# A change to a kernel

A Trainium2 kernel in raw Bass. Each change is traced through the code before it is run; then its result is given, and at the end why.

## The inputs

From the reference program:

~~~python
D_MODEL = 1024
BATCH = 1
SEQ = 128
DEPTH = 2
DEC_BATCH = 1
DEC_SEQ = 256
PAST_LEN = 128
GRID_W = 64
N_EVEN = (DEPTH + 1) // 2
N_ODD = DEPTH // 2
H_RET = 4
RET_DK = 128
RET_DV = 128
RET_W = H_RET * RET_DV
RET_CHUNK = 128
H_DIFF = 4
DIFF_QK = 64
DIFF_V = 128
DIFF_W = H_DIFF * DIFF_V
Q_BLOCK = 128
ROPE_BASE = 10000.0
HY_BANDS = 16
HY_EMB = 1 + 2 * HY_BANDS
HY_FH = 64
HY_DECAY_TARGET = 1e-2
HY_FAST = 0.3
HY_SLOW = 1.5
HY_SHIFT = 0.05
N_EXPERTS = 16
N_GROUPS = 4
TOP_K = 2
D_FF_EXPERT = 512
ALPHA = (2 * DEPTH) ** 0.25
BETA = (8 * DEPTH) ** -0.25
LN_EPS = 1e-5
kernel_name = 'hybrid_retention_diffattn_hyena_moe_diffusion_step'
~~~

The reference program's inputs, by name, type and shape:

~~~text
x_prompt: float32 [1, 128, 1024]
x_sample: float32 [1, 256, 1024]
cache_diff_k: float32 [1, 1, 128, 4, 128]
cache_diff_v: float32 [1, 1, 128, 4, 128]
state_ret_fwd: float32 [1, 1, 4, 128, 128]
state_ret_bwd: float32 [1, 1, 4, 128, 128]
c: float32 [1, 1024]
c_ctx: float32 [1024]
ada_w: float32 [2, 1024, 6144]
ada_b: float32 [2, 6144]
ln_w: float32 [2, 2, 1024]
ln_b: float32 [2, 2, 1024]
ev_w_in: float32 [1, 1024, 3584]
ev_w_out: float32 [1, 1024, 1024]
ret_decay_fwd: float32 [1, 4]
ret_decay_bwd: float32 [1, 4]
ret_gn_w: float32 [1, 512]
diff_lambda: float32 [1, 4, 64]
diff_subln_w: float32 [1, 128]
hy_w_in: float32 [1, 1024, 3072]
hy_conv_w: float32 [1, 3, 3072]
hy_conv_b: float32 [1, 3072]
hy_ffn_w1: float32 [1, 33, 64]
hy_ffn_b1: float32 [1, 64]
hy_ffn_w2: float32 [1, 64, 64]
hy_ffn_b2: float32 [1, 64]
hy_ffn_w3: float32 [1, 64, 2048]
hy_freq: float32 [1, 64]
hy_filter_bias: float32 [1, 1024]
hy_w_out: float32 [1, 1024, 1024]
router_w: float32 [1024, 16]
router_bias: float32 [16]
moe_w_gate: float32 [2, 16, 1024, 512]
moe_w_up: float32 [2, 16, 1024, 512]
moe_w_down: float32 [2, 16, 512, 1024]
~~~

## The kernel

This version passes the check below. Parts that the changes do not touch are left out, as marked.

~~~python
import math
from contextlib import ExitStack
import concourse.bass as bass
from concourse import mybir
import numpy as np
F32 = mybir.dt.float32
I32 = mybir.dt.int32
ACT = mybir.ActivationFunctionType
ALU = mybir.AluOpType
AX = mybir.AxisListType.X
P = 128
D = 1024
KT = D // P
NT = 3
T = NT * P
# ... lines 16 to 18 left out
NE = 16
# ... lines 20 to 27 left out
ALPHA = 4 ** 0.25
EPS = 1e-5
LAM_INIT = 0.8 - 0.6 * math.exp(0.0)
QK_SCALE = 64 ** -0.5
# ... lines 32 to 39 left out
ADA_ORDER = [(0, 0), (0, 1), (0, 3), (0, 2), (0, 4), (0, 5), (1, 0), (1, 1), (1, 2), (1, 3), (1, 4), (1, 5)]
# ... lines 41 to 54 left out
def ring_slots():
# ... lines 56 to 58 left out
    held, full, before = [None] * MOE_RING, [], []
    for n, slot in enumerate(slots):
        seen[slot] += 1
        full.append(16 * seen[slot])
        before.append(held[slot])
# ... lines 64 to 71 stand in the diff
    0, 128, 256, 384, 512, 640, 768, 1024, 1280, 1408)
M_N = 1536
# ... lines 74 to 85 left out
def constants():
    i = np.arange(P)
    keep = np.zeros((P, K_N))
# ... lines 89 to 91 left out
    keep[:, K_KEYG:K_KEYG + NG] = NG - np.arange(NG)
    keep[:, K_KEYE:K_KEYE + NE] = NE - np.arange(NE)
    n_ctx, n_smp = 2 * CTX - 1, 2 * (T - CTX) - 1
    keep[:, K_WF] = np.where(i == 0, 1, 2) / n_ctx
    keep[:, K_WF + 1] = np.where(i == 0, 1, 2) / n_smp
    keep[:, K_WF + 2] = 2 / n_smp
# ... lines 98 to 103 stand in the diff
    scale = P ** -0.5
    mix[:, M_RELF:M_RELF + P] = np.maximum(rel, 0)
    mix[:, M_RELB:M_RELB + P] = np.maximum(-rel, 0)
    mix[:, M_MF:M_MF + P] = (rel >= 0) * scale
    mix[:, M_MB:M_MB + P] = (rel <= 0) * scale
# ... lines 109 to 141 left out
def trunk_program(nc, a, out):
    ctx = ExitStack()
    with ctx:
        def sb(name, shape, dt=F32):
            return ctx.enter_context(nc.sbuf_tensor(name, shape, dt))
        def sem(name):
            return ctx.enter_context(nc.semaphore(name))
        ring = sb("ring", [P, RING, CHUNK])
        x = sb("x", [P, NT, D])
# ... lines 151 to 157 stand in the diff
        order = sb("order", [1, NE], I32)
        ada_bias = sb("ada_bias", [P, 512])
        bank = [ctx.enter_context(nc.psum_tensor(f"bank{i}", [P, 512], F32))[:, :] for i in range(8)]
        slots = nc.dram_tensor("slot_rows", [(MAX_BLOCKS + 4) * BLK, D], F32).ap()
        gates = nc.dram_tensor("gate_rows", [2, 2, 2, D], F32).ap()
        def at(off, *dims, rows=P, src=arena):
            n = math.prod(dims)
            v = src[0:rows, off:off + n]
            if len(dims) == 2:
                return v.rearrange("p (a b) -> p a b", b=dims[1])
            if len(dims) == 3:
                return v.rearrange("p (a b c) -> p a b c", b=dims[1], c=dims[2])
            return v
        top = [0]
        def tiny(*dims, rows=P):
            off = top[0]
            top[0] += math.prod(dims)
            return at(off, *dims, rows=rows, src=small)
        ident = keep[:, K_ID:K_ID + P]
        tri = keep[:, K_TRI:K_TRI + P]
# ... lines 178 to 184 stand in the diff
        gn_w = tiny(512)
        lam_in = tiny(4, 64)
        subln = tiny(P)
        decay = tiny(2 * H)
        lg = tiny(2 * H)
# ... lines 190 to 193 left out
        stats = tiny(NT, 12)
        mv = tiny(NT, 2)
        sd = tiny(NT)
        rstd = tiny(NT)
# ... lines 198 to 204 left out
        QR, KR, VR, GR, QD, KD, VD = range(EV_CHUNKS)
# ... lines 206 to 216 left out
        zeros = at(18432, D, rows=BLK)
        decay_bwd = s1[:, 0]
        qrT = at(0, H, T, src=hf)
        krT = at(1536, H, T, src=hf)
        rope_tmp = at(0, 512, src=xf)
# ... lines 222 to 230 stand in the diff
        silu_g = at(3840, FT, BLK)
        act_rows = at(3968, FT, BLK)
# ... lines 233 to 236 left out
        picked = at(8192, NT, 2, D)
        x0T = at(0, KT, T)
# ... lines 239 to 245 left out
        vT = at(15360, 2, T)
        dft = at(17408, DFT_N)
        feat = at(18688, T, rows=EMB)
        arg = at(16384, T, rows=FH)
        turns = at(16768, T, rows=FH)
# ... lines 251 to 258 stand in the diff
        score, sel, selm, eq, oh0, oh1, mask, soff = [rt(k, NT, NE) for k in range(8)]
        hi2, lo2 = rt(8, NT * NG, 2), rt(9, NT * NG, 2)
        m1, m2, gs, pen = [at(R0 + 480 + 12 * k, NT * NG) for k in range(4)]
        rmx = at(R0 + 528, NT)
        nblk, base, blk, weight, rank, places = [at(R0 + 540 + 16 * k, n) for k, n in enumerate((NE, NE, NE, NE, SORTED, NE))]
# ... lines 264 to 268 left out
        wsel = tiny(3, NT)
        mx = tiny(12, 2)
        nmx = tiny(12, 2)
        ssum = tiny(12, 2)
        rsum = tiny(12, 2)
        hstat = tiny(H, 6)
        hmv = tiny(NT, H, 2)
        hsd_ = tiny(NT, H)
# ... lines 277 to 283 stand in the diff
        mixc_in, ck_in = sem("mixc_in"), sem("ck_in")
        act_chain, dve_chain = sem("act_chain"), sem("dve_chain")
        cond_act, condT_mm, condT_rdy = sem("cond_act"), sem("condT_mm"), sem("condT_ready")
        ada_mm, mod_row, modT_mm, modT_rdy = sem("ada_mm"), sem("mod_row"), sem("modT_mm"), sem("modT_ready")
        gate_out = [sem(f"gate_out{n}") for n in range(4)]
        xT_mm, hT_act, hT_dve = sem("xT_mm"), sem("hT_act"), sem("hT_dve")
        lg_rdy, tab_act, tab_dve = sem("lg_ready"), sem("tab_act"), sem("tab_dve")
        proj_mm, proj_act, proj_dve = sem("proj_mm"), sem("proj_act"), sem("proj_dve")
        qkT_mm, qkT_act, qkT_dve = sem("qkT_mm"), sem("qkT_act"), sem("qkT_dve")
        rsc_mm, rsc_dve, kz_dve, kv_mm, kv_act, kv_dve = [sem(n) for n in (
            "rsc_mm", "rsc_dve", "kz_dve", "kv_mm", "kv_act", "kv_dve")]
        ret_mm, ret_var, ret_sd, ret_dve = [sem(n) for n in ("ret_mm", "ret_var", "ret_sd", "ret_dve")]
        dsc_mm, dmax, dexp, dcomb, daT_mm, daT, dpv_mm = [sem(n) for n in (
            "dsc_mm", "dmax", "dexp", "dcomb", "daT_mm", "daT", "dpv_mm")]
        att_ss, att_sd, att_dve = sem("att_ss"), sem("att_sd"), sem("att_dve")
        cT_mm, cT_act, cT_dve = sem("cT_mm"), sem("cT_act"), sem("cT_dve")
        mix_mm = [sem("mix_mm0"), sem("mix_mm1")]
# ... lines 301 to 306 stand in the diff
        MS = [{n: sem(f"{n}_{layer}") for n in (
            "row_in0", "row_in1", "row_rdy", "rowT_mm", "rowT", "gu_mm", "silu", "gated", "act", "down_mm", "evac_dve", "evac_act",
            "stored0", "stored1")} for layer in range(2)]
        fmm, farg, fsin = sem("filter_mm"), sem("filter_arg"), sem("filter_sin")
        hyc_mm, hyc = sem("hycols_mm"), sem("hycols")
        hy_mm, hy_act, hy_dve = sem("hy_mm"), sem("hy_act"), sem("hy_dve")
        taps_in = [sem("taps_in0"), sem("taps_in1")]
        dft_in = sem("dft_in")
        tap_mm, tap_dve, sp_mm, sp_act, ut_mm, ut_act, us_mm, us_dve, inv_mm, inv_dve = [sem(n) for n in (
            "tap_mm", "tap_dve", "spec_mm", "spec_act", "ut_mm", "ut_act", "us_mm", "us_dve", "inv_mm", "inv_dve")]
        lnrow_in = sem("lnrow_in")
        gathered = [sem(f"gathered{t}") for t in range(NT)]
        out_done = sem("out_done")
        idle_set = sem("idle_set")
        router_in = sem("router_in")
        first_in = sem("first_in")
        x_out = sem("x_out")
        OUT_DMAS = 4
# ... lines 325 to 328 left out
        def chunk_at(*what):
            return BEFORE.index(what) if what in BEFORE else HYBRID1 + BETWEEN.index(what)
# ... lines 331 to 333 left out
        def used(n):
            name, layer, c = chunk_of(n)
            if name == "ada":
                return ada_mm, ADA_ORDER.index((layer, c // 2)) + 1
            if name == "ev_in":
# ... lines 339 to 345 stand in the diff
            s = SLOT[n]
            return ring[:, s, :] if s < RING else at(SPARE + (s - RING) * CHUNK, CHUNK)
        def slot8(n):
            return slot_of(n).rearrange("p (k n) -> p k n", k=KT)
# ... lines 350 to 355 left out
        def expert_matrix(sp, layer, e, s, j):
            src = a[("moe_w_gate", "moe_w_up", "moe_w_down")[j]][layer].rearrange("e d f -> (e d) f")
            rows = D if j < 2 else 512
            src = src[bass.ds(e * rows, rows), :].rearrange("(p k) n -> p k n", p=P)
            dst = slot8(s + j) if j < 2 else slot4(s + j)
            sp.dma_start(dst, src).then_inc(ring_full[SLOT[s + j]], 16)
# ... lines 362 to 365 left out
            return reg
        def wait_counted(eng, semaphore, reg, step):
# ... lines 368 to 387 stand in the diff
            pool.wait_ge(mod_row, ADA_ORDER.index((l, q)) + 1)
            for j in range(4):
                pool.dma_start(gates[l, n % 2, :, j * HALF:j * HALF + HALF],
                               mod_rows[q][j * 32:j * 32 + 2, :]).then_inc(gate_out[n], 16)
        def pool_moe(pool, l):
# ... lines 393 to 422 left out
            pool.tensor_tensor(idle, wsel[:, 0, 0:1], wsel[:, 0, 0:1], ALU.add).then_inc(idle_set, 1)
# ... lines 424 to 432 left out
            for t in range(NT):
                for r in range(2):
                    pool.indirect_dma_start(picked[:, t, r, :], None, slots[:, :],
                                            bass.IndirectOffsetOnAxis(ap=idx[:, r * NT + t:r * NT + t + 1], axis=0)).then_inc(gathered[t], 16)
        def hy_half_loads(pool, half):
            for k in range(2):
                pool.dma_start(w3[half][:, k, :], a["hy_ffn_w3"][0][:, k * D + half * 512:k * D + half * 512 + 512]).then_inc(taps_in[half], 16)
# ... lines 440 to 445 left out
        def act_ada(act, l, q, b):
            act.wait_ge(ada_mm, ADA_ORDER.index((l, q)) + 1)
            act.activation(mod_rows[q], b[:, 0:HALF], ACT.Copy).then_inc(mod_row, 1)
        def pe_condition(pe):
            pe.wait_ge(cond_act, 1)
            pe.transpose(bank[7][:, 0:16], cond_rows, ident[0:16, 0:16]).then_inc(condT_mm, 1)
# ... lines 452 to 465 left out
        def pe_ada_columns(pe, l, q, b):
            pe.wait_ge(mod_row, ADA_ORDER.index((l, q)) + 1)
# ... lines 468 to 470 left out
        def dve_ada_columns(dve, l, q, b):
            dve.wait_ge(modT_mm, COLUMN_PAIRS.index((l, q)) + 1)
            src = b[:, 0:2 * P].rearrange("p (j o s) -> p o j s", j=2, o=4)[:, :, :, 0:2]
            dst = modT[:, 8 * q:8 * q + 8, :].rearrange("p (o j) g -> p o j g", o=4)
            if q in (0, 3):
                dve.tensor_copy(dst, src).then_inc(modT_rdy, 1)
            else:
                dve.tensor_scalar(dst, src, 1.0, None, ALU.add).then_inc(modT_rdy, 1)
# ... lines 479 to 488 stand in the diff
            pe.wait_ge(hT_act, 4)
            pe.wait_ge(hT_dve, 4)
            for c in range(EV_CHUNKS):
                n = chunk_at("ev_in", 0, c)
# ... lines 493 to 506 left out
        def pe_mixer(pe):
# ... lines 508 to 562 left out
            def to_keys(u):
                t = u // H
                pe.wait_ge(dcomb, u + 1)
                if u >= 1:
                    pe.wait_ge(daT, u)
# ... lines 568 to 570 left out
            def values(u):
                t, h = divmod(u, H)
                pe.wait_ge(daT, u + 1)
# ... lines 574 to 577 left out
                last.then_inc(dpv_mm, 1)
# ... lines 579 to 581 left out
            pe.wait_ge(mod_row, ADA_ORDER.index((0, 2)) + 1)
            for u in range(12):
# ... lines 584 to 586 left out
                if u == 1:
                    pe.wait_ge(ret_dve, 3)
# ... lines 589 to 594 left out
            for k in range(KT):
                if k == 3:
                    pe.wait_ge(mod_row, ADA_ORDER.index((0, 5)) + 1)
                for t in range(NT):
                    src = proj[:, t, QR if k < 4 else QD, (k % 4) * P:(k % 4 + 1) * P]
                    last = pe.transpose(bank[k][:, t * P:(t + 1) * P], src, ident)
                last.then_inc(cT_mm, 1)
# ... lines 602 to 626 stand in the diff
                for j in range(4):
                    last = pe.transpose(bank[u][:, j * P:(j + 1) * P], hT[:, 4 * half + j, t * P:(t + 1) * P], ident)
# ... lines 629 to 686 left out
            stores = pe.value_load(trips[0:1, 1:2], min_val=NE // 2, max_val=MAX_BLOCKS // 2)
            pe.wait_ge(S["rowT"], stores * 2 + 1)
# ... lines 689 to 696 stand in the diff
                if c >= 3:
                    pe.wait_ge(hy_dve, c - 2)
                if c == 2:
                    pe.wait_ge(dft_in, 16 * 4)
                    pe.matmul(bank[7][0:FH, 0:T], w1, feat, start=True, stop=True).then_inc(fmm, 1)
                if c == 5:
                    pe.wait_ge(fsin, 1)
                    pe.matmul(bank[7][0:FH, 0:T], w2, sinT, start=True, stop=True).then_inc(fmm, 1)
# ... lines 705 to 732 left out
            for half in range(2):
# ... lines 734 to 756 left out
                if half == 0:
                    input_to_tokens(1)
                    taps(NT)
                    pe.wait_ge(modT_rdy, 8)
                pe.wait_ge(us_dve, NT * (half + 1))
                for j in range(4):
# ... lines 763 to 769 left out
                    for i in range(4):
                        comp, m = divmod(i, 2)
                        o = 256 + (comp * 2 + m) * 256
# ... lines 773 to 779 stand in the diff
            return 2 * (m % 2)
# ... lines 781 to 783 left out
        def pe_dft(pe, o, src, m, comp):
# ... lines 785 to 787 left out
            for t in range(2):
                off = 256 + (comp * 2 + t) * 256 + (m - 1) * P
# ... lines 790 to 795 left out
        def chain(eng, s, count):
            def link(ins):
                count[0] += 1
                ins.then_inc(s, 1)
                eng.wait_ge(s, count[0])
# ... lines 801 to 804 left out
        def hy_dst(c):
            return x0T[:, c, :] if c < 8 else ufT[:, c - 8, :] if c < 16 else vT[:, c % 2, :]
        def mod_cols(m):
            sh = 24 * (m % 2)
            return (lambda k, g: modT[:, sh + 8 + k, g:g + 1]), (lambda k, g: modT[:, sh + k, g:g + 1])
        def act_modulate(act, m):
# ... lines 811 to 817 stand in the diff
        def dve_modulate(dve, m):
# ... lines 819 to 896 stand in the diff
            act.activation(score.rearrange("p t e -> p (t e)"), bank[7][:, 0:NT * NE], ACT.Sigmoid).then_inc(rscore, 1)
            for u in range(6):
                act.wait_ge(htok_mm, 6 * l + u + 1)
                act.activation(h_tok[:, u // 2, :].rearrange("p (k j s) -> p j s k", k=KT, j=KT)[:, u % 2 * 4:u % 2 * 4 + 4],
                               bank[u].rearrange("p (j s k) -> p j s k", j=4, k=KT), ACT.Copy).then_inc(htok_act, 1)
# ... lines 902 to 906 left out
            with act.Fori(0, pairs) as pair:
                for odd in range(2):
# ... lines 909 to 912 left out
                    act.activation(slot_out[odd][:, HALF:2 * HALF], bank[5][2 * BLK:4 * BLK, 0:HALF], ACT.Copy).then_inc(S["evac_act"], 1)
# ... lines 914 to 919 left out
        def dve_moe(dve, link, l):
            S = MS[l]
            dve.wait_ge(rscore, l + 1)
            dve.wait_ge(router_in, 32)
# ... lines 924 to 1025 left out
        def _(sp):
            for dst, src in ((cond_rows[0:8, :], a["c_ctx"].rearrange("(k p) -> k p", p=P)),
                             (cond_rows[8:16, :], a["c"][0].rearrange("(k p) -> k p", p=P)), (keep[:, :], a["c_keep"])):
                sp.dma_start(dst, src).then_inc(first_in, 16)
            sp.wait_ge(bias_zero, 1)
            sp.dma_start(ada_bias[0:24, :], a["ada_b"].rearrange("l (c n) -> (l c) n", n=512)).then_inc(first_in, 16)
            def load(n):
# ... lines 1033 to 1035 left out
                elif before is not None:
                    sp.wait_ge(*used(before))
                sp.dma_start(slot8(n), chunk_src(n)).then_inc(ring_full[SLOT[n]], 16)
            def expert_through(layer, e, j):
                ends = sp.value_load(table[0:1, bass.ds(e + 1, 1)], min_val=1, max_val=MAX_BLOCKS)
                if j < 2:
                    sp.wait_ge(MS[layer]["gu_mm"], ends)
                else:
                    sp.wait_ge(MS[layer]["down_mm"], ends)
            def load_moe(layer, first):
                for e in (0, 2, 1):
                    if e == 2 and layer == 0:
                        sp.wait_ge(cT_mm, KT)
# ... lines 1049 to 1054 stand in the diff
                            sp.wait_ge(modT_mm, 4 * (layer + 1))
                            sp.wait_ge(gate_out[2 * layer], 64)
                            sp.wait_ge(gate_out[2 * layer + 1], 64)
                        elif SLOT[n] < STAGING:
                            sp.wait_ge(*used(PREVIOUS[n]))
                        expert_matrix(sp, layer, e, first + 3 * e, j)
                sp.wait_ge(table_rdy, layer + 1)
                sp.wait_ge(order_rdy, layer + 1)
# ... lines 1063 to 1074 left out
            load_moe(0, MOE0)
            for n in range(HYBRID1, MOE1):
# ... lines 1077 to 1090 stand in the diff
            pool.dma_start(cv, a["cache_diff_v"][0, 0]).then_inc(mix_in, 16)
            pool.wait_ge(hyc_mm, 1)
# ... lines 1093 to 1095 left out
            for b in range(0, MAX_BLOCKS + 4, ZERO_STEP):
                pool.dma_start(rows[:, b:b + ZERO_STEP, :],
                               zeros.rearrange("p (o n) -> p o n", o=1).to_broadcast([BLK, ZERO_STEP, D])).then_inc(zeroed, 16)
            pool.wait_ge(xT_mm, KT)
            pool.dma_start(ck_raw, a["cache_diff_k"][0, 0].rearrange("t h d -> t (h d)")).then_inc(ck_in, 16)
            pool.wait_ge(proj_act, act_proj_count(KD))
            pool.dma_start(out[2][0, 0].rearrange("t h d -> t (h d)"), proj[:, 0, KD, :]).then_inc(out_done, 16)
            pool.wait_ge(proj_act, act_proj_count(VD))
            pool.dma_start(out[3][0, 0].rearrange("t h d -> t (h d)"), proj[:, 0, VD, :]).then_inc(out_done, 16)
# ... lines 1105 to 1123 stand in the diff
            pool.dma_start(w1, a["hy_ffn_w1"][0]).then_inc(dft_in, 16)
            pool.dma_start(w2, a["hy_ffn_w2"][0]).then_inc(dft_in, 16)
            hy_half_loads(pool, 0)
            pool.wait_ge(hy_mm, HY_T)
# ... lines 1128 to 1136 stand in the diff
        def tensor_program(pe):
            pe.wait_ge(first_in, 16 * 4)
# ... lines 1139 to 1144 left out
            pe.transpose(bank[7][:, 128:232], hy_rows, ident[0:104, 0:104]).then_inc(hyc_mm, 1)
            pe.wait_ge(x_in, 32)
# ... lines 1147 to 1154 stand in the diff
            pe_ada_columns(pe, 1, 0, bank[0])
            pe_ada(pe, 1, 2, bank[2])
            pe_ada_columns(pe, 1, 1, bank[1])
            pe_ada(pe, 1, 3, bank[7])
# ... lines 1159 to 1166 stand in the diff
            link = chain(act, act_chain, [0])
            one_dma = [
                (decay[:, 0:H], a["ret_decay_fwd"].to_broadcast([P, H])),
                (decay[:, H:2 * H], a["ret_decay_bwd"].to_broadcast([P, H])),
                (lam_in.rearrange("p a b -> p (a b)"), a["diff_lambda"].rearrange("o a b -> o (a b)").to_broadcast([P, 256])),
# ... lines 1172 to 1178 left out
            for dst, src in one_dma:
                act.dma_start(dst, src).then_inc(const_in, 16)
# ... lines 1181 to 1189 left out
            act.activation(lgt[:, 0, :], decay, ACT.Exp, scale=math.log(2.0)).then_inc(tab_act, 1)
# ... lines 1191 to 1202 left out
            act.activation(g_chunk, lg, ACT.Exp, scale=float(P)).then_inc(tab_act, 1)
            for c in range(EV_CHUNKS):
                for t in range(1 if c in ROPED else NT):
                    act.wait_ge(proj_mm, NT * c + t + 1)
                    act.activation(proj[:, t, c, :], bank[3 * (c % 2) + t], ACT.Silu if c == GR else ACT.Copy).then_inc(proj_act, 1)
                if c == 2:
                    act_ada(act, 0, 3, bank[6])
            for u in range(0, 17, 2):
                act.wait_ge(qkT_mm, u + 1)
                if u < 16:
                    act.activation(QKT[u // 4][1][:, u % 4, :], bank[u % 8][:, 0:T], ACT.Copy).then_inc(qkT_act, 1)
                else:
                    act.activation(ckT.rearrange("p h t -> p (h t)"), bank[0], ACT.Copy).then_inc(qkT_act, 1)
            for s in range(2):
                act.wait_ge(kv_mm, s + 1)
                act.wait_ge(zeroed, 16 * ZERO_DMAS)
                act.activation(s_out[:, s].rearrange("p h e -> p (h e)"), bank[3 + s], ACT.Copy).then_inc(kv_act, 1)
            for t in range(NT):
                act.wait_ge(ret_var, t + 1)
                act.activation(hsd_[:, t, :], hmv[:, t, :, 1], ACT.Sqrt, bias=eps_col, scale=1.0).then_inc(ret_sd, 1)
            def exps(u):
# ... lines 1224 to 1228 left out
                for r in range(2):
                    last = act.activation(probs[:, u % 2, r, 0:n], bank[2 * (u % 2) + r][:, 0:n], ACT.Exp,
                                          bias=nmx[:, u, r:r + 1], scale=QK_SCALE, accum_out=ssum[:, u, r:r + 1])
                last.then_inc(dexp, 1)
            act.wait_ge(ret_mm, 3)
# ... lines 1234 to 1236 left out
            for u in range(12):
                act.wait_ge(daT_mm, u + 1)
                if u >= 2:
                    act.wait_ge(dpv_mm, u - 1)
                n = P if u < H else 3 * P
                act.activation(adT[:, u % 2, 0:n], bank[4][:, 0:n], ACT.Copy).then_inc(daT, 1)
                if u < 10:
                    exps(u + 2)
            for t in range(NT):
                act.wait_ge(att_ss, t + 1)
                act.activation(hsd_[:, t, :], hmv[:, t, :, 0], ACT.Sqrt, bias=eps_col, scale=1.0 / P).then_inc(att_sd, 1)
            act_ada(act, 0, 4, bank[4])
            act_ada(act, 0, 5, bank[3])
# ... lines 1250 to 1257 stand in the diff
            for c in range(HY_T):
                if c == 2:
# ... lines 1260 to 1267 left out
                act.activation(hy_dst(c), bank[c % 3][:, 0:T], ACT.Identity, bias=hy_cols[:, 72 + c:73 + c],
                               scale=hy_cols[:, 24 + c:25 + c]).then_inc(hy_act, 1)
            for half in range(2):
                for t in range(NT):
                    act.wait_ge(ut_mm, NT * half + t + 1)
                    act.activation(u_tok[:, t, :], bank[4 + t], ACT.Copy).then_inc(ut_act, 1)
                act_ada(act, 1, 4 + half, bank[6 if half else 7])
                for m in range(NT):
# ... lines 1276 to 1283 stand in the diff
        def vector_program(dve):
# ... lines 1285 to 1290 stand in the diff
                            bank[7][:, 0:16].rearrange("p (g k) -> p g k", g=2)).then_inc(condT_rdy, 1)
            dve_ada_columns(dve, 0, 0, bank[0])
# ... lines 1293 to 1309 left out
            dve.wait_ge(xT_mm, KT)
# ... lines 1311 to 1314 left out
            dve.tensor_tensor(lg, lgt[:, 3, :], is0, ALU.subtract).then_inc(lg_rdy, 1)
# ... lines 1316 to 1322 left out
            for c in ROPED:
# ... lines 1324 to 1327 left out
                for t in (1, 2):
                    dve.wait_ge(proj_mm, NT * c + t + 1)
                    src, dst = bank[3 * (c % 2) + t], proj[:, t, c, :]
# ... lines 1331 to 1403 left out
            dve.wait_ge(ret_dve, 3)
            for t in range(NT):
                dve.wait_ge(dpv_mm, H * (t + 1))
# ... lines 1407 to 1414 left out
            for t in range(NT):
                dve.wait_ge(att_sd, t + 1)
                link(dve.reciprocal(hrs[:, t, :], hsd_[:, t, :]))
                for h in range(H):
                    hs = slice(h * P, (h + 1) * P)
                    last = dve.scalar_tensor_tensor(proj[:, t, QD, hs], bank[5 + t][:, hs], hrs[:, t, h:h + 1], subln, ALU.mult, ALU.mult)
                last.then_inc(att_dve, 1)
            for k in range(1, KT, 2):
# ... lines 1423 to 1430 stand in the diff
                dve_ada_columns(dve, 1, q, bank[b])
            dve_modulate(dve, 2)
# ... lines 1433 to 1459 left out
            def window_taps(u):
# ... lines 1461 to 1471 left out
                dve.tensor_tensor(b, tmp, b, ALU.subtract).then_inc(tap_dve, 1)
# ... lines 1473 to 1475 left out
            for half in range(2):
# ... lines 1477 to 1479 left out
                for m in range(NT):
# ... lines 1481 to 1483 left out
                    hr, hs = spec[:, 0, m, :], spec[:, 1, m, :]
# ... lines 1485 to 1491 left out
                    dve.tensor_tensor(hs, prod[:, 2, :], prod[:, 3, :], ALU.add).then_inc(us_dve, 1)
# ... lines 1493 to 1495 left out
                for j in range(4):
                    k = 4 * half + j
                    dve.wait_ge(inv_mm, k + 1)
# ... lines 1499 to 1506 stand in the diff
        'ada_w', 'ada_b', 'ln_w', 'ln_b', 'ev_w_in', 'ev_w_out', 'ret_decay_fwd', 'ret_decay_bwd', 'ret_gn_w',
        'diff_lambda', 'diff_subln_w', 'hy_w_in', 'hy_conv_w', 'hy_conv_b', 'hy_ffn_w1', 'hy_ffn_b1', 'hy_ffn_w2',
        'hy_ffn_b2', 'hy_ffn_w3', 'hy_freq', 'hy_filter_bias', 'hy_w_out', 'router_w', 'router_bias',
# ... lines 1510 to 1524 left out
~~~

## The check

Each version is built for the chip and then run in the instruction-level simulator with its race detector on. The run must end, and the outputs must be finite and agree with the reference within bounds. A version can fail by a data race, a semaphore race, a deadlock, NaN or inf, wrong values, a read of memory that it has not written, or a refusal by the build. The simulator fills memory that was never written with NaN and refuses most reads of bytes that still belong to an earlier tile.

## Change 1, to the kernel above

~~~diff
--- before.py
+++ after.py
@@ -64,8 +64,8 @@
         held[slot] = n
     return slots, full, before
 SLOT, FULL, PREVIOUS = ring_slots()
-K_ID, K_TRI, K_ONE, K_KEYG, K_KEYE, K_WF, K_LEFT, K_J, K_RANK, K_BEFORE = 0, 128, 256, 384, 388, 404, 407, 408, 409, 422
-K_N = 678
+K_ID, K_TRI, K_ONE, K_KEYG, K_KEYE, K_WF, K_LEFT, K_J, K_RANK, K_BEFORE, K_FOLD = 0, 128, 256, 384, 388, 404, 407, 408, 409, 422, 678
+K_N = 694
 FIRST = 3
 SORTED = NE - FIRST
 M_RELF, M_RELB, M_MF, M_MB, M_XI, M_XB, M_RC, M_RS, M_DC, M_DS = (
@@ -98,6 +98,7 @@
     keep[:, K_LEFT] = P - 1 - i
     keep[:, K_J] = i
     keep[:, K_RANK:K_RANK + SORTED] = position_ranks()
+    keep[:, K_FOLD:K_FOLD + NE] = (i[:, None] % 32 == np.arange(NE)[None, :])
     keep[:, K_BEFORE:K_BEFORE + NE * NE] = np.tril(np.ones((NE, NE)), -1).reshape(-1)
     mix = np.zeros((P, M_N))
     rel = i[None, :] - i[:, None]
@@ -151,7 +152,7 @@
         hT = sb("hT", [P, KT, T])
         arena = sb("arena", [P, 19456])
         keep = sb("keep", [P, K_N])
-        small = sb("small", [P, 1664])
+        small = sb("small", [P, 1760])
         idx = sb("idx", [P, 2 * NT], I32)
         table = sb("table", [1, NE + 1], I32)
         trips = sb("trips", [1, 2], I32)
@@ -178,7 +179,7 @@
         ones = keep[:, K_ONE:K_ONE + P]
         xf = x[:, :, :].rearrange("p t d -> p (t d)")
         hf = hT[:, :, :].rearrange("p k t -> p (k t)")
-        router_w = tiny(KT, NE)
+        router_w = tiny(KT, 32)
         router_b = tiny(NE)
         condT = tiny(KT * 2 + 32)
         modT = tiny(48, 2)
@@ -222,9 +223,9 @@
         qxi = at(0, 4, H, P, src=xf)
         kz23 = at(2048, 2, 512, src=xf)
         ck_raw = at(2560, 512, src=xf)
-        probs = at(0, 2, 2, 384, src=xf)
-        adiff = at(1536, 2, 384, src=xf)
-        adT = at(2304, 2, 384, src=xf)
+        probs = at(7680, 2, 2, 384)
+        adiff = at(14848, 2, 384)
+        adT = at(15616, 2, 384)
         h_tok = at(0, NT, D)
         slot_in = at(3072, 512, rows=2 * BLK)
         slot_inT = at(3584, KT, BLK)
@@ -251,8 +252,16 @@
         sinT = at(19072, T, rows=FH)
         w1 = at(9216, FH, rows=EMB)
         w2 = at(9344, FH, rows=FH)
-        xf_rows = hf.rearrange("p (t d) -> p t d", t=NT)
-        LN_AT = [(0, at(4096, NT, D)), (14336, None), (3072, xf_rows), (14336, None)]
+        LN_ROWS = 14336
+        TILE_ROWS = [((512, 1024), (1536, 4096), (2560, 4608), (5120, 6144)),
+                     ((3072, 3584), (4096, 4608), (5120, 5632), (6144, 6656))]
+        ROWS_DUE = [128, 192, 320, 384]
+        logit_parts = at(2048, T)
+        def x_place(t, k):
+            b, c = ((6, 7), (0, 1), (2, 3))[t][k // 4], k % 4
+            if t == NT - 1 and k >= 6:
+                b, c = 4, k - 6
+            return bank[b][:, c * P:(c + 1) * P]
         R0 = 4736
         def rt(k, *dims):
             return at(R0 + 48 * k, *dims)
@@ -277,7 +286,8 @@
         hrs = tiny(NT, H)
         eps_col = tiny(1)
         idle = tiny(1)
-        assert top[0] <= 1664
+        warm = tiny(1)
+        assert top[0] <= 1760
         ring_full = [sem(f"ring_full{s}") for s in range(MOE_RING)]
         const_in, x_in, mix_in, hy_in_s = [sem(n) for n in ("const_in", "x_in", "mix_in", "hy_in")]
         bias_zero = sem("bias_zero")
@@ -301,6 +311,8 @@
         ln_in, ln_var, ln_sd, ln_rstd, ln_nrm, ln_w, x_rdy = [sem(n) for n in (
             "ln_in", "ln_var", "ln_sd", "ln_rstd", "ln_nrm", "ln_w", "x_ready")]
         x_again = sem("x_again")
+        tile_var, tile_sd, x_half, xT_half = [sem(n) for n in ("tile_var", "tile_sd", "x_half", "xT_half")]
+        tile_act, tile_dve, parts_mm, parts_act = [sem(n) for n in ("tile_act", "tile_dve", "parts_mm", "parts_act")]
         rlog_mm, rscore, htok_mm, htok_act = [sem(n) for n in ("rlog_mm", "rscore", "htok_mm", "htok_act")]
         mask_rdy, pos_mm, table_rdy, idx_rdy, zero_rdy, trips_rdy, order_rdy, zeroed, scattered, ln_first = [sem(n) for n in (
             "mask_ready", "pos_mm", "table_ready", "idx_ready", "zero_ready", "trips_ready", "order_ready", "zeroed", "scattered", "rows_scaled")]
@@ -339,7 +351,7 @@
                 return proj_mm, NT * (c + 1)
             if name == "hy_in":
                 return hy_mm, 4 * (c + 1)
-            return mix_mm[0 if name == "ev_out" else 1], NT * (c + 1)
+            return mix_mm[0 if name == "ev_out" else 1], 2 * NT - 1 + c
         def full(n):
             return ring_full[SLOT[n]], FULL[n]
         def slot_of(n):
@@ -368,20 +380,26 @@
             eng.wait_ge(semaphore, reg)
             eng.reg_add(reg, reg, step)
         def ln_rows(pool, n):
-            off = LN_AT[n][0]
             l, s = n // 2, n % 2
-            g = at(off, 2, D)
+            g = at(LN_ROWS, 2, D)
             pool.wait_ge(gate_out[n], 64)
             for group in range(2):
                 pool.dma_start(g[:, group, :], gates[l, s, group:group + 1, :].to_broadcast([P, D])).then_inc(lnrow_in, 16)
-            pool.dma_start(at(off + 2 * D, D), a["ln_w"][l, s:s + 1, :].to_broadcast([P, D])).then_inc(lnrow_in, 16)
-            pool.dma_start(at(off + 3 * D, D), a["ln_b"][l, s:s + 1, :].to_broadcast([P, D])).then_inc(lnrow_in, 16)
+            pool.dma_start(at(LN_ROWS + 2 * D, D), a["ln_w"][l, s:s + 1, :].to_broadcast([P, D])).then_inc(lnrow_in, 16)
+            pool.dma_start(at(LN_ROWS + 3 * D, D), a["ln_b"][l, s:s + 1, :].to_broadcast([P, D])).then_inc(lnrow_in, 16)
+        def tile_row(n, kind, half):
+            return at(TILE_ROWS[n // 2][kind][half], 512)
+        def tile_rows(pool, n):
+            l = n // 2
+            pool.wait_ge(gate_out[n], 64)
+            for kind, src in enumerate((gates[l, 0, 0:1, :], gates[l, 0, 1:2, :], a["ln_w"][l, 0:1, :], a["ln_b"][l, 0:1, :])):
+                for half in range(2):
+                    pool.dma_start(tile_row(n, kind, half), src[:, half * 512:half * 512 + 512].to_broadcast([P, 512])).then_inc(lnrow_in, 16)
         def ln_sum(n, t):
-            r = LN_AT[n][1]
-            return picked[:, t, 0, :] if r is None else r[:, t, :]
+            return picked[:, t, 0, :]
         def pool_ln(pool, n):
-            b = at(LN_AT[n][0] + 3 * D, D)
-            pool.wait_ge(ln_w, n + 1)
+            b = at(LN_ROWS + 3 * D, D)
+            pool.wait_ge(ln_w, n // 2 + 1)
             pool.tensor_tensor(x[:, 0, :], ln_sum(n, 0), b, ALU.add).then_inc(x_rdy, 1)
         def pool_gates(pool, n):
             l, q = GATE_PAIRS[n]
@@ -479,10 +497,10 @@
         def pe_modulate(pe, m):
             for k in range(KT):
                 if k >= 4:
-                    pe.wait_ge(hT_dve if k % 2 else hT_act, 4 * m + (k - 4) // 2 + 1)
+                    pe.wait_ge(hT_dve if k % 2 else hT_act, 2 * m + (k - 4) // 2 + 1)
                 for t in range(NT):
                     if k == 0 and m > 0:
-                        pe.wait_ge(x_rdy, NT * (m - 1) + t + 1)
+                        pe.wait_ge(x_rdy, t + 1)
                     last = pe.transpose(bank[3 + k % 4][:, t * P:(t + 1) * P], x[:, t, k * P:(k + 1) * P], ident)
                 last.then_inc(xT_mm, 1)
         def pe_projections(pe):
@@ -602,25 +620,49 @@
             pe.wait_ge(cT_act, 4)
             pe.wait_ge(cT_dve, 4)
             pe_ada_columns(pe, 0, 4, bank[7])
-            pe_output(pe, chunk_at("ev_out", 0, 0), hT, mix_mm[0])
-        def pe_output(pe, n0, src, done):
-            for half in range(2):
+            pe_output(pe, 0, chunk_at("ev_out", 0, 0), hT)
+        def pe_output(pe, l, n0, src):
+            def output(t, half):
                 pe.wait_ge(*full(n0 + half))
-                for t in range(NT):
-                    for k in range(KT):
-                        last = pe.matmul(bank[2 * t + half], src[:, k, t * P:(t + 1) * P], slot8(n0 + half)[:, k, :],
-                                         start=k == 0, stop=k == KT - 1)
-                    last.then_inc(done, 1)
+                for k in range(KT):
+                    last = pe.matmul(bank[2 * t + half], src[:, k, t * P:(t + 1) * P], slot8(n0 + half)[:, k, :],
+                                     start=k == 0, stop=k == KT - 1)
+                last.then_inc(mix_mm[l], 1)
+            def to_channels(t):
+                for half in range(2):
+                    pe.wait_ge(x_half, 2 * NT * l + 2 * t + half + 1)
+                    for j in range(4):
+                        k = 4 * half + j
+                        last = pe.transpose(x_place(t, k), x[:, t, k * P:(k + 1) * P], ident)
+                    last.then_inc(xT_half, 1)
+            def route(t):
+                pe.wait_ge(tile_act, 2 * NT * l + 2 * t + 2)
+                if t == NT - 1:
+                    pe.wait_ge(tile_dve, l + 1)
+                for k in range(KT):
+                    q = k % 4
+                    last = pe.matmul(bank[6][32 * q:32 * q + 32, t * P:(t + 1) * P], router_w[:, k, :], hT[:, k, t * P:(t + 1) * P],
+                                     start=k < 4, stop=k >= 4)
+                last.then_inc(parts_mm, 1)
+            output(0, 0)
+            output(0, 1)
+            output(1, 0)
+            output(1, 1)
+            output(2, 0)
+            to_channels(0)
+            output(2, 1)
+            pe.wait_ge(router_in, 32)
+            to_channels(1)
+            route(0)
+            route(1)
+            to_channels(2)
+            route(2)
         def pe_moe(pe, l, first):
             S = MS[l]
-            m = 2 * l + 1
-            pe.wait_ge(hT_act, 4 * (m + 1))
-            pe.wait_ge(hT_dve, 4 * (m + 1))
-            pe.wait_ge(router_in, 32)
+            pe.wait_ge(parts_act, l + 1)
             for t in range(NT):
-                for k in range(KT):
-                    last = pe.matmul(bank[7][:, t * NE:(t + 1) * NE], hT[:, k, t * P:(t + 1) * P], router_w[:, k, :],
-                                     start=k == 0, stop=k == KT - 1)
+                last = pe.matmul(bank[7][:, t * NE:(t + 1) * NE], logit_parts[:, t * P:(t + 1) * P], keep[:, K_FOLD:K_FOLD + NE],
+                                 start=True, stop=True)
             last.then_inc(rlog_mm, 1)
             for u in range(6):
                 t, half = divmod(u, 2)
@@ -689,8 +731,8 @@
             pe.wait_ge(S["evac_dve"], stores * 2 + 1)
             pe.wait_ge(S["evac_act"], stores * 2 + 1)
         def pe_hyena(pe):
-            pe.wait_ge(hT_act, 4 * 3)
-            pe.wait_ge(hT_dve, 4 * 3)
+            pe.wait_ge(hT_act, 4 * 2)
+            pe.wait_ge(hT_dve, 4 * 2)
             for c in range(HY_T):
                 n = chunk_at("hy_in", 0, c // 4)
                 pe.wait_ge(*full(n))
@@ -773,7 +815,8 @@
                         last = pe.matmul(b[:, P:T], spec[:, comp, 1 + m, js], dft[:, o:o + 256], start=i == 0, stop=i == 3)
                     last.then_inc(inv_mm, 1)
             pe.wait_ge(inv_dve, KT)
-            pe_output(pe, chunk_at("hy_out", 0, 0), x0T, mix_mm[1])
+            pe.wait_ge(mod_row, ADA_ORDER.index((1, 5)) + 1)
+            pe_output(pe, 1, chunk_at("hy_out", 0, 0), x0T)
         def tap_bank(u):
             return 2 * (u % 2)
         def us_bank(m):
@@ -811,7 +854,7 @@
             scale, shift = mod_cols(m)
             act.wait_ge(modT_rdy, 2 * (m + 1))
             for k in range(0, KT, 2):
-                act.wait_ge(xT_mm, KT * m + k + 1)
+                act.wait_ge(xT_mm, KT * (m // 2) + k + 1)
                 for g, ts in enumerate((slice(0, P), slice(P, T))):
                     last = act.activation(hT[:, k, ts], bank[3 + k % 4][:, ts], ACT.Identity, bias=shift(k, g), scale=scale(k, g))
                 last.then_inc(hT_act, 1)
@@ -819,78 +862,119 @@
             scale, shift = mod_cols(m)
             dve.wait_ge(modT_rdy, 2 * (m + 1))
             for k in range(1, KT, 2):
-                dve.wait_ge(xT_mm, KT * m + k + 1)
+                dve.wait_ge(xT_mm, KT * (m // 2) + k + 1)
                 for g, ts in enumerate((slice(0, P), slice(P, T))):
                     last = dve.tensor_scalar(hT[:, k, ts], bank[3 + k % 4][:, ts], scale(k, g), shift(k, g), ALU.mult, ALU.add)
                 last.then_inc(hT_dve, 1)
         def act_ln(act, n):
+            j = n // 2
             if n == 1:
                 act_ada(act, 1, 0, bank[0])
-            if n % 2:
-                for t in range(NT):
-                    if n == 1 and t == 2:
-                        act_ada(act, 1, 1, bank[1])
-                    act.wait_ge(gathered[t], 32 * (n // 2 + 1))
-                    act.activation(ln_sum(n, t), ln_sum(n, t), ACT.Copy, scale=wsel[:, 0, t:t + 1]).then_inc(ln_first, 1)
             for t in range(NT):
-                act.wait_ge(ln_var, NT * n + t + 1)
+                if n == 1 and t == 2:
+                    act_ada(act, 1, 1, bank[1])
+                act.wait_ge(gathered[t], 32 * (j + 1))
+                act.activation(ln_sum(n, t), ln_sum(n, t), ACT.Copy, scale=wsel[:, 0, t:t + 1]).then_inc(ln_first, 1)
+            for t in range(NT):
+                act.wait_ge(ln_var, NT * j + t + 1)
                 act.activation(sd[:, t:t + 1], mv[:, t, 1:2], ACT.Sqrt, bias=eps_col, scale=1.0).then_inc(ln_sd, 1)
                 if t == 0:
-                    act.wait_ge(ln_rstd, n + 1)
+                    act.wait_ge(ln_rstd, j + 1)
                     act.activation(ln_sum(n, 0), ln_sum(n, 0), ACT.Identity, bias=nmr[:, 0:1], scale=rstd[:, 0:1]).then_inc(ln_nrm, 1)
                     if n == 1:
                         act_ada(act, 1, 2, bank[2])
             if n == 1:
                 act_ada(act, 1, 3, bank[7])
+        def act_tiles(act, n):
+            l, m = n // 2, n + 1
+            scale, shift = mod_cols(m)
+            def root(t):
+                act.wait_ge(tile_var, NT * l + t + 1)
+                act.activation(sd[:, t:t + 1], mv[:, t, 1:2], ACT.Sqrt, bias=eps_col, scale=1.0).then_inc(tile_sd, 1)
+            def channels(t, half, count=4):
+                g = 0 if t == 0 else 1
+                act.wait_ge(xT_half, 2 * NT * l + 2 * t + half + 1)
+                for j in range(count):
+                    k = 4 * half + j
+                    last = act.activation(hT[:, k, t * P:(t + 1) * P], x_place(t, k), ACT.Identity,
+                                          bias=shift(k, g), scale=scale(k, g))
+                last.then_inc(tile_act, 1)
+            act.wait_ge(modT_rdy, 2 * (m + 1))
+            root(0)
+            root(1)
+            channels(0, 0)
+            channels(0, 1)
+            channels(1, 0)
+            root(2)
+            channels(1, 1)
+            act.activation(warm, eps_col, ACT.Sigmoid)
+            channels(2, 0)
+            channels(2, 1, count=2)
+            act.wait_ge(parts_mm, NT * (l + 1))
+            act.activation(logit_parts, bank[6][:, 0:T], ACT.Copy).then_inc(parts_act, 1)
         def dve_ln(dve, link, n):
-            off = LN_AT[n][0]
-            g, w, b = at(off, 2, D), at(off + 2 * D, D), at(off + 3 * D, D)
-            def gated_half(t, half):
-                hs = slice(half * 512, half * 512 + 512)
-                return dve.tensor_tensor(ln_sum(n, t)[:, hs], bank[2 * t + half], g[:, 0 if t == 0 else 1, hs], ALU.mult)
+            c = n // 2
+            g, w, b = at(LN_ROWS, 2, D), at(LN_ROWS + 2 * D, D), at(LN_ROWS + 3 * D, D)
             def total(t):
                 r = ln_sum(n, t)
                 gt = g[:, 0 if t == 0 else 1, :]
-                if n % 2 == 0:
-                    dve.wait_ge(mix_mm[n // 2], NT + t + 1)
-                    gated_half(t, 1).then_inc(ln_in, 1)
-                else:
-                    dve.wait_ge(gathered[t], 32 * (n // 2 + 1))
-                    dve.wait_ge(ln_first, NT * (n // 2) + t + 1)
-                    link(dve.scalar_tensor_tensor(r, picked[:, t, 1, :], wsel[:, 1, t:t + 1], r, ALU.mult, ALU.add))
-                    dve.tensor_tensor(r, r, gt, ALU.mult).then_inc(ln_in, 1)
-                dve.wait_ge(ln_in, NT * n + t + 1)
+                dve.wait_ge(gathered[t], 32 * (c + 1))
+                dve.wait_ge(ln_first, NT * c + t + 1)
+                link(dve.scalar_tensor_tensor(r, picked[:, t, 1, :], wsel[:, 1, t:t + 1], r, ALU.mult, ALU.add))
+                link(dve.tensor_tensor(r, r, gt, ALU.mult))
                 link(dve.scalar_tensor_tensor(r, x[:, t, :], ALPHA, r, ALU.mult, ALU.add))
                 dve.bn_stats(stats[:, t, 0:6], r[:, 0:512])
                 link(dve.bn_stats(stats[:, t, 6:12], r[:, 512:1024]))
                 dve.bn_aggr(mv[:, t, :], stats[:, t, :]).then_inc(ln_var, 1)
-            dve.wait_ge(lnrow_in, 64 * (n + 1))
-            if n % 2 == 0:
-                for t in range(NT):
-                    dve.wait_ge(mix_mm[n // 2], t + 1)
-                    gated_half(t, 0)
-            if n == 0:
-                dve.wait_ge(x_again, 32)
+            dve.wait_ge(lnrow_in, ROWS_DUE[n])
             total(0)
             total(1)
-            dve.wait_ge(ln_sd, NT * n + 1)
+            dve.wait_ge(ln_sd, NT * c + 1)
             link(dve.reciprocal(rstd[:, 0:1], sd[:, 0:1]))
             dve.tensor_scalar(nmr[:, 0:1], mv[:, 0, 0:1], rstd[:, 0:1], -1.0, ALU.mult, ALU.mult).then_inc(ln_rstd, 1)
             def centre(t):
-                dve.wait_ge(ln_var, NT * n + t + 1)
+                dve.wait_ge(ln_var, NT * c + t + 1)
                 link(dve.scalar_tensor_tensor(ln_sum(n, t), ln_sum(n, t), mv[:, t, 0:1], w, ALU.subtract, ALU.mult))
             def rescale(t):
-                dve.wait_ge(ln_sd, NT * n + t + 1)
+                dve.wait_ge(ln_sd, NT * c + t + 1)
                 link(dve.reciprocal(rstd[:, t:t + 1], sd[:, t:t + 1]))
-                dve.wait_ge(x_rdy, NT * n + t)
+                dve.wait_ge(x_rdy, NT * c + t)
                 dve.scalar_tensor_tensor(x[:, t, :], ln_sum(n, t), rstd[:, t:t + 1], b, ALU.mult, ALU.add).then_inc(x_rdy, 1)
             centre(1)
-            dve.wait_ge(ln_nrm, n + 1)
+            dve.wait_ge(ln_nrm, c + 1)
             dve.tensor_tensor(ln_sum(n, 0), ln_sum(n, 0), w, ALU.mult).then_inc(ln_w, 1)
             total(2)
             rescale(1)
             centre(2)
             rescale(2)
+        def dve_tiles(dve, link, n):
+            l, m = n // 2, n + 1
+            scale, shift = mod_cols(m)
+            dve.wait_ge(lnrow_in, ROWS_DUE[n])
+            if n == 0:
+                dve.wait_ge(x_again, 32)
+            for t in range(NT):
+                halves = [x[:, t, 512 * half:512 * half + 512] for half in range(2)]
+                for half, xh in enumerate(halves):
+                    dve.wait_ge(mix_mm[l], 2 * t + half + 1)
+                    y = bank[2 * t + half]
+                    link(dve.tensor_tensor(y, y, tile_row(n, 0 if t == 0 else 1, half), ALU.mult))
+                    link(dve.scalar_tensor_tensor(xh, xh, ALPHA, y, ALU.mult, ALU.add))
+                    last = dve.bn_stats(stats[:, t, 6 * half:6 * half + 6], xh)
+                link(last)
+                dve.bn_aggr(mv[:, t, :], stats[:, t, :]).then_inc(tile_var, 1)
+                dve.wait_ge(tile_sd, NT * l + t + 1)
+                link(dve.reciprocal(rstd[:, t:t + 1], sd[:, t:t + 1]))
+                for half, xh in enumerate(halves):
+                    link(dve.scalar_tensor_tensor(xh, xh, mv[:, t, 0:1], tile_row(n, 2, half), ALU.subtract, ALU.mult))
+                    dve.scalar_tensor_tensor(xh, xh, rstd[:, t:t + 1], tile_row(n, 3, half), ALU.mult, ALU.add).then_inc(x_half, 1)
+            t = NT - 1
+            dve.wait_ge(modT_rdy, 2 * (m + 1))
+            dve.wait_ge(xT_half, 2 * NT * (l + 1))
+            for k in (6, 7):
+                last = dve.tensor_scalar(hT[:, k, t * P:(t + 1) * P], x_place(t, k),
+                                         scale(k, 1), shift(k, 1), ALU.mult, ALU.add)
+            last.then_inc(tile_dve, 1)
         def act_moe(act, l):
             S = MS[l]
             act.wait_ge(rlog_mm, l + 1)
@@ -1049,6 +1133,7 @@
                         sp.wait_ge(out_done, 16 * OUT_DMAS)
                     if e == 2 and layer == 1:
                         sp.wait_ge(inv_dve, KT)
+                        sp.wait_ge(lnrow_in, ROWS_DUE[2])
                     for j in range(3):
                         n = first + 3 * e + j
                         if SLOT[n] == STAGING:
@@ -1077,14 +1162,14 @@
                 load(n)
             load_moe(1, MOE1)
             for t in range(NT):
-                sp.wait_ge(x_rdy, 3 * NT + t + 1)
+                sp.wait_ge(x_rdy, NT + t + 1)
                 sp.dma_start(out[0][0] if t == 0 else out[1][0, (t - 1) * P:t * P, :], x[:, t, :]).then_inc(x_out, 16)
             sp.wait_ge(x_out, 16 * NT)
             sp.wait_ge(out_done, 16 * OUT_DMAS)
         @block.gpsimd
         def gpsimd_program(pool):
             pool.dma_start(mixc, a["c_mix"]).then_inc(mixc_in, 16)
-            pool.dma_start(router_w, a["router_w"].rearrange("(k p) e -> p k e", p=P)).then_inc(router_in, 16)
+            pool.dma_start(router_w[:, :, 0:NE], a["router_w"].rearrange("(k p) e -> p k e", p=P)).then_inc(router_in, 16)
             pool.dma_start(router_b, a["router_bias"].rearrange("(o e) -> o e", o=1).to_broadcast([P, NE])).then_inc(router_in, 16)
             pool.dma_start(s0[:, 0], a["state_ret_fwd"][0, 0].rearrange("h d e -> d h e")).then_inc(mix_in, 16)
             pool.dma_start(s0[:, 1], a["state_ret_bwd"][0, 0].rearrange("h d e -> d h e")).then_inc(mix_in, 16)
@@ -1105,19 +1190,18 @@
             pool.wait_ge(kv_act, 2)
             for k in range(2):
                 pool.dma_start(out[4 + k][0, 0].rearrange("h d e -> d h e"), s_out[:, k]).then_inc(out_done, 16)
-            pool_gates(pool, 0)
-            pool.wait_ge(daT, 12)
-            pool.wait_ge(dpv_mm, 12)
+            pool.wait_ge(ret_mm, NT)
             pool.dma_start(x[:, 0, :], a["x_prompt"][0]).then_inc(x_again, 16)
             pool.dma_start(x[:, 1:3, :], a["x_sample"][0].rearrange("(t p) d -> p t d", p=P)).then_inc(x_again, 16)
+            pool_gates(pool, 0)
+            pool.wait_ge(ret_dve, NT)
+            pool.wait_ge(out_done, 16 * OUT_DMAS)
+            tile_rows(pool, 0)
             pool_gates(pool, 1)
-            pool.wait_ge(cT_mm, KT)
-            pool.wait_ge(out_done, 16 * 4)
-            ln_rows(pool, 0)
-            pool_ln(pool, 0)
+            pool.wait_ge(x_half, 2 * NT)
             pool_moe(pool, 0)
             pool_ln(pool, 1)
-            pool.wait_ge(x_rdy, 2 * NT)
+            pool.wait_ge(x_rdy, NT)
             pool.dma_start(dft, a["c_dft"]).then_inc(dft_in, 16)
             pool.dma_start(feat, a["c_feat"]).then_inc(dft_in, 16)
             pool_gates(pool, 2)
@@ -1128,9 +1212,8 @@
             hy_half_loads(pool, 1)
             pool_gates(pool, 3)
             pool.wait_ge(inv_dve, KT)
-            ln_rows(pool, 2)
-            pool_ln(pool, 2)
-            pool.wait_ge(x_rdy, 9)
+            tile_rows(pool, 2)
+            pool.wait_ge(x_half, 4 * NT)
             pool_moe(pool, 1)
             pool_ln(pool, 3)
         @block.tensor
@@ -1147,8 +1230,6 @@
             pe_modulate(pe, 0)
             pe_projections(pe)
             pe_mixer(pe)
-            pe.wait_ge(ln_in, NT)
-            pe_modulate(pe, 1)
             pe_moe(pe, 0, MOE0)
             pe_ada(pe, 1, 0, bank[0])
             pe_ada(pe, 1, 1, bank[1])
@@ -1159,8 +1240,6 @@
             pe_ada_columns(pe, 1, 3, bank[7])
             pe_modulate(pe, 2)
             pe_hyena(pe)
-            pe.wait_ge(ln_in, 3 * NT)
-            pe_modulate(pe, 3)
             pe_moe(pe, 1, MOE1)
         @block.scalar
         def scalar_program(act):
@@ -1250,8 +1329,7 @@
             for k in range(0, KT, 2):
                 act.wait_ge(cT_mm, k + 1)
                 act.activation(hT[:, k, :], bank[k][:, 0:T], ACT.Copy).then_inc(cT_act, 1)
-            act_ln(act, 0)
-            act_modulate(act, 1)
+            act_tiles(act, 0)
             act_moe(act, 0)
             act_ln(act, 1)
             act_modulate(act, 2)
@@ -1276,8 +1354,7 @@
                     for comp in range(2):
                         act.wait_ge(sp_mm, 2 * (NT * half + m) + comp + 1)
                         act.activation(spec[:, comp, m, :], bank[2 + comp], ACT.Copy, scale=keep[:, K_WF + m:K_WF + m + 1]).then_inc(sp_act, 1)
-            act_ln(act, 2)
-            act_modulate(act, 3)
+            act_tiles(act, 2)
             act_moe(act, 1)
             act_ln(act, 3)
         @block.vector
@@ -1285,6 +1362,7 @@
             link = chain(dve, dve_chain, [0])
             dve.memset(ada_bias[:, :], 0.0).then_inc(bias_zero, 1)
             dve.memset(eps_col, EPS)
+            dve.memset(router_w[:, :, NE:32], 0.0)
             dve.memset(condT[:, 2 * KT:], 0.0)
             dve.wait_ge(condT_mm, 1)
             dve.tensor_copy(condT[:, 0:2 * KT].rearrange("p (k g) -> p g k", g=2),
@@ -1423,8 +1501,7 @@
                 dve.wait_ge(cT_mm, k + 1)
                 dve.tensor_copy(hT[:, k, :], bank[k][:, 0:T]).then_inc(cT_dve, 1)
             dve_ada_columns(dve, 0, 4, bank[7])
-            dve_ln(dve, link, 0)
-            dve_modulate(dve, 1)
+            dve_tiles(dve, link, 0)
             dve_moe(dve, link, 0)
             dve_ln(dve, link, 1)
             for q, b in ((0, 0), (1, 1), (3, 7)):
@@ -1499,8 +1576,7 @@
                     link(dve.scalar_tensor_tensor(ufT[:, k, :], ufT[:, k, :], hy_cols[:, 96 + k:97 + k], bank[inv_bank(k)][:, 0:T],
                                                   ALU.mult, ALU.add))
                     dve.tensor_tensor(x0T[:, k, :], x0T[:, k, :], ufT[:, k, :], ALU.mult).then_inc(inv_dve, 1)
-            dve_ln(dve, link, 2)
-            dve_modulate(dve, 3)
+            dve_tiles(dve, link, 2)
             dve_moe(dve, link, 1)
             dve_ln(dve, link, 3)
 _INS = ['x_prompt', 'x_sample', 'cache_diff_k', 'cache_diff_v', 'state_ret_fwd', 'state_ret_bwd', 'c', 'c_ctx',
~~~

### Trace

1. The diff, hunk by hunk.
   - `K_FOLD` = 678..694 is added to `keep`, with a 0/1 pattern `i % 32 == e`.
   - `small` grows 1664 → 1760, `router_w` becomes `tiny(KT, 32)`, and `warm` is added.
   - `probs`, `adiff` and `adT` move from `xf` to arena 7680, 14848 and 15616.
   - `LN_AT` is replaced by `LN_ROWS`, `TILE_ROWS`, `ROWS_DUE`, `logit_parts` (2048..2432) and `x_place`.
   - Eight semaphores are new: `tile_var`, `tile_sd`, `x_half`, `xT_half`, `tile_act`, `tile_dve`, `parts_mm`, `parts_act`.
   - `used` changes for the output chunks, and the counts in `pe_modulate`, `pe_hyena`, `act_modulate`, `dve_modulate` and the LN functions are renumbered.
   - `pe_output` is rewritten per tile with transposes and routing. `act_tiles` and `dve_tiles` are new, and `pe_moe` folds four partial logits.
   - SP gets a `lnrow_in` wait, and its output waits on `x_rdy` are renumbered. Pool reloads x earlier and loads tile rows. DVE zeroes the router padding.

2. Row counts. `tile_rows` issues 4 kinds × 2 halves = 8 DMAs, so 128; `ln_rows` issues 4, so 64. The running totals are 128, 192, 320, 384, which equal `ROWS_DUE`. Every wait is for the full total at that point, and each later batch is issued only after that wait has passed, so no partial completion of a later DMA can satisfy it.

3. Output order. `mix_mm[l]` reaches 1..6 for (0,0),(0,1),(1,0),(1,1),(2,0),(2,1). DVE waits `2 * t + half + 1`, which matches. Weight chunk 0 is last read by (2,0), count 5, and chunk 1 by count 6; `2 * NT - 1 + c` gives 5 and 6. The ring may be refilled then.

4. PSUM banks. Does a transpose land on a bank still being read?
   - Tile 0 goes to banks 6 and 7. Bank 6 was evacuated before `pe.wait_ge(cT_act, 4)`; bank 7's column copy precedes `x_half` on DVE, whose queue is strict FIFO.
   - Tile 1 goes to banks 0 and 1 after `x_half` ≥ 3, when DVE has finished tile 0's banks.
   - Tile 2 goes to banks 2 and 3, and k = 6, 7 to bank 4, after `x_half` 5 and 6; DVE is then done with banks 4 and 5.
   - ACT reads k = 4, 5 from bank 3 while DVE reads bank 4, so the two readers never share a bank.

   In layer 1 the new `mod_row` wait frees bank 6 from `act_ada(act, 1, 5, ...)`, and `inv_dve` ≥ 8 covers the inverse banks. No collision remains.

5. Router accumulation. `route(0)` writes bank 6 after `tile_act` ≥ 2, when ACT has read it. k = 0..3 start quadrants 0..3, and k = 4..7 add to the same quadrants. Tile 1's start clears the bits of bank × quadrant and not tile 0's data, as the Trainium skill's PSUM page states, and tile 0 is already complete. The fold multiplies 128 partitions by `i % 32 == e`, giving the sum of four quadrants per expert. Rows 16..31 come from columns zeroed by `dve.memset(router_w[:, :, NE:32], 0.0)`, the first instructions of DVE, long before `x_half`. The product is finite and correct.

6. Waiting cycle? ACT runs root(0), root(1), channels(0,0), (0,1), (1,0), root(2), channels(1,1), then tile 2. root(1) needs `mix_mm` 4, produced before PE waits for any `x_half`. PE's `to_channels(0)` needs `tile_sd` 1. `to_channels(1)` needs root(1), which precedes ACT's first `xT_half` wait. root(2) needs output (2,1), issued before `to_channels(1)`. channels(1,0) needs `xT_half` 3, which needs only root(1). `route(1)` needs `tile_act` 4, and channels(1,1) needs `xT_half` 4, already issued. Tile 2 then follows root(2). The order has no cycle.

7. hT overwrite in layer 0. The output matmuls read hT and ACT overwrites it. channels(0,·) writes columns 0..127 after `xT_half` 1; both tile 0 matmuls precede that transpose, and PE completes matmuls in program order. Tiles 1 and 2 are written only after `xT_half` 3, behind output (2,1). All reads come first.

8. DVE arithmetic. `y` is rewritten in PSUM as fp32, with one PSUM input per instruction. Each dependent step has a `link`, and `mv` is read after `tile_sd`, which follows `bn_aggr`'s increment. The formula (x − mean)·w·rstd + b equals layer norm. x is fresh through `dve.wait_ge(x_again, 32)`.

9. Renumbered counts. hT increments now come from m = 0 and 2, four each. For m = 2, k = 4 waits 2·2 + 1 = 5, the first of the second group; hyena waits 8. `xT_mm` waits 8 + k + 1. `x_rdy` gives 3 per layer: Pool 1, rescale(1) 2, rescale(2) 3, and SP waits 4..6 for layer 1. `modT_rdy` 4 and 8 are reached before the tile sections. These agree.

10. Arena, tile rows. `TILE_ROWS[0]` uses offsets 512, 1024, 1536, 4096, 2560, 4608, 5120, 6144. The base of `proj` is left out; if it is 0 with a tile stride of 3584, these are KR, VR, GR and KD of tiles 0 and 1. All are dead after `ret_dve` ≥ 3 and `out_done` ≥ 64, both awaited. QR, QD and VD are untouched. Layer 1's 3072..7168 is filled after `inv_dve` ≥ 8. `logit_parts` misses layer 0's rows; in layer 1 it covers x0T, whose last matmul precedes `parts_mm`. `h_tok` overwrites it only after `rlog_mm`. Ordered.

11. Arena, `probs`. Under the same layout, 7680..9216 is KR, VR and GR of tile 2. KR and VR are finished at `ret_mm` 3, which ACT awaits. GR of tile 2 (8704..9216) is read by the retention gating, ending at `ret_dve` 3. exps(1) writes 8832..8960 there. ACT has no visible wait on `ret_dve`; safety needs DVE to gate before it releases the maxima for unit 1. The DVE lines for that order are left out, as is the start of `exps`. This stays open. The neighbours of `adiff` and `adT` at 14848..16384 are also left out.

12. Early reload of x. `ret_mm` ≥ 3 means PE has finished with `qxi` and `kz23`; `ck_raw` was transposed earlier on the same in-order engine. The attention scratch has left `xf`. Some `xf` names are left out, but every printed one is dead by then.

13. Space. `small` and `keep` grow by 384 + 64 = 448 bytes per partition. `RING` is left out, so the total cannot be formed. `router_w` plus `warm` add 129 elements against 96, so the old top must have been at most 1631; the printed `tiny` calls sum to about 1427 before the omitted ones. Not decided here.

14. Weighing. Banks, counts, the fold and the new handshakes all close. The riskiest access is the exponentials' write over GR of tile 2. No printed line closes it directly: it rests on the DVE order between gating and maxima. Nothing printed shows a failure, so a pass is the likelier outcome, with a data race at `probs` as the main alternative.

Verdict before the run: it passes the check (chance of passing: 66 in 100).

### Result

The version passed the check. It also gave the right result on a Trainium2 chip.

## Why change 1 passed

A near version failed with a data race:

~~~text
PsumBankConflict: PSUM bank conflict (core 0): Activation READ(bank3) and the earlier DVE READ(bank3) both use PSUM bank 3, partitions 0-31, and nothing orders them: the earlier instruction is DVE instruction #295 and engine Activation is only synchronized with DVE instructions through #293.
[cut]
~~~

From that version to this one:

~~~diff
--- before.py
+++ after.py
@@ -258,5 +258,9 @@
         ROWS_DUE = [128, 192, 320, 384]
         logit_parts = at(2048, T)
-        X_BANKS = [(6, 7), (0, 1), (2, 3)]
+        def x_place(t, k):
+            b, c = ((6, 7), (0, 1), (2, 3))[t][k // 4], k % 4
+            if t == NT - 1 and k >= 6:
+                b, c = 4, k - 6
+            return bank[b][:, c * P:(c + 1) * P]
         R0 = 4736
         def rt(k, *dims):
@@ -630,5 +634,5 @@
                     for j in range(4):
                         k = 4 * half + j
-                        last = pe.transpose(bank[X_BANKS[t][half]][:, j * P:(j + 1) * P], x[:, t, k * P:(k + 1) * P], ident)
+                        last = pe.transpose(x_place(t, k), x[:, t, k * P:(k + 1) * P], ident)
                     last.then_inc(xT_half, 1)
             def route(t):
@@ -893,5 +897,5 @@
                 for j in range(count):
                     k = 4 * half + j
-                    last = act.activation(hT[:, k, t * P:(t + 1) * P], bank[X_BANKS[t][half]][:, j * P:(j + 1) * P], ACT.Identity,
+                    last = act.activation(hT[:, k, t * P:(t + 1) * P], x_place(t, k), ACT.Identity,
                                           bias=shift(k, g), scale=scale(k, g))
                 last.then_inc(tile_act, 1)
@@ -969,5 +973,5 @@
             dve.wait_ge(xT_half, 2 * NT * (l + 1))
             for k in (6, 7):
-                last = dve.tensor_scalar(hT[:, k, t * P:(t + 1) * P], bank[X_BANKS[t][1]][:, (k - 4) * P:(k - 3) * P],
+                last = dve.tensor_scalar(hT[:, k, t * P:(t + 1) * P], x_place(t, k),
                                          scale(k, 1), shift(k, 1), ALU.mult, ALU.add)
             last.then_inc(tile_dve, 1)
~~~

The fragile place is the last tile's upper half. After `xT_half` reaches 6 in layer 0 (12 in layer 1), ACT evacuates k = 4, 5 while DVE evacuates k = 6, 7. Neither engine waits for the other there.

In the near version both pairs lay in bank 3, as `X_BANKS[t][1]` gives for t = 2. The message reports exactly an Activation read and a DVE read of bank 3 with nothing ordering them. It does not name the source lines, so the pair is likely `channels(2, 1, count=2)` against the `tensor_scalar` for k = 6, 7. DVE's older read of bank 3 as the output of tile 1 is ordered by `x_half` and the transposes.

The deciding rule is in the message, and the Trainium skill's PSUM page agrees: two different engines may not use one bank and quadrant at once, reads against reads included. Disjoint columns do not help.

The passing version sends k = 6, 7 to bank 4 by `b, c = 4, k - 6`, for the transpose as well as for DVE's read. Bank 4 is free by then: `to_channels(2)` waits for `x_half` 6 before the upper half, after DVE has consumed both outputs of tile 2. The near version on a chip was not run.

The trace in hindsight. The forecast was right. Step 4 decided it: ACT reads k = 4, 5 in bank 3 while DVE reads bank 4, and the PE write to bank 4 follows `x_half` 6. The layout in steps 10 and 11 assumed that `proj` starts at 0. Step 11 left open GR of tile 2 under `probs` (`exps(1)` writes 8832..8960) and the neighbours of `adiff` and `adT`; the checked run reported no race there, though the ordering lines remain unprinted. Step 13's space doubt is settled by the build: the top fits in 1760. Step 12 rested in part on left-out `xf` names.

To carry over. When evacuation of one transposed tile is split between ACT and DVE, check the bank each engine reads at the same time, not only the columns, and check that any substitute bank has been released before TensorE writes it.
